# A change to a kernel

A Trainium2 kernel in raw Bass. Each change is traced through the code before it is run; then its result is given, and at the end why.

## The inputs

From the reference program:

~~~python
D_MODEL = 1024
BATCH = 1
SEQ = 512
DEPTH = 2
N_MIXERS = 2
N_RET_LAYERS = (DEPTH + N_MIXERS - 1) // N_MIXERS
N_S5_LAYERS = DEPTH // N_MIXERS
N_MOD = 9
D_FF = 2816
RET_HEADS = 4
RET_QK_DIM = D_MODEL // RET_HEADS
RET_V_DIM = 2 * D_MODEL // RET_HEADS
RET_CHUNK = 128
ROPE_THETA = 10000.0
S5_GROUP = 16
S5_GROUPS = D_MODEL // S5_GROUP
S5_STATE = 64
DT_MIN = 0.001
DT_MAX = 0.1
NORM_EPS = 1e-6
GN_EPS = 1e-5
kernel_name = "hybrid_retention_s5_macaron_adaln"
_drawn_inputs = setup_inputs
def setup_inputs(seed: int = 0) -> dict:
    key = jax.random.key(seed)
    ks = jax.random.split(key, 20)
    D, f32 = D_MODEL, jnp.float32
    G, P, K = S5_GROUPS, S5_STATE, S5_GROUP
    nrm = lambda k, shape, s: jax.random.normal(k, shape, f32) * s
    x = nrm(ks[0], (BATCH, SEQ, D), 1.0)
    c = nrm(ks[1], (BATCH, D), 1.0)
    positions = jnp.broadcast_to(jnp.arange(SEQ, dtype=jnp.int32), (BATCH, SEQ))
    ada_w = nrm(ks[2], (DEPTH, D, N_MOD * D), 0.5 * D ** -0.5)
    ada_b = nrm(ks[3], (DEPTH, N_MOD * D), 0.01)
    norm_g = 1.0 + nrm(ks[4], (DEPTH, 3, D), 0.02)
    ffn_w_in = nrm(ks[5], (DEPTH, 2, D, 2 * D_FF), D ** -0.5)
    ffn_w_out = nrm(ks[6], (DEPTH, 2, D_FF, D), D_FF ** -0.5)
    ret_in_w = 2 * RET_HEADS * RET_QK_DIM + 2 * RET_HEADS * RET_V_DIM
    ret_w_in = nrm(ks[7], (N_RET_LAYERS, D, ret_in_w), D ** -0.5)
    ret_w_out = nrm(ks[8], (N_RET_LAYERS, RET_HEADS * RET_V_DIM, D), (RET_HEADS * RET_V_DIM) ** -0.5)
    s5_a_re = -0.5 + nrm(ks[9], (N_S5_LAYERS, G, P), 0.01)
    s5_a_im = jnp.broadcast_to(math.pi * jnp.arange(P, dtype=f32), (N_S5_LAYERS, G, P))
    s5_b_re = nrm(ks[10], (N_S5_LAYERS, G, P, K), (2 * K) ** -0.5)
    s5_b_im = nrm(ks[11], (N_S5_LAYERS, G, P, K), (2 * K) ** -0.5)
    s5_c_re = nrm(ks[12], (N_S5_LAYERS, G, K, P), (2 * P) ** -0.5)
    s5_c_im = nrm(ks[13], (N_S5_LAYERS, G, K, P), (2 * P) ** -0.5)
    s5_d = nrm(ks[14], (N_S5_LAYERS, D), 1.0)
    s5_log_dt = jax.random.uniform(ks[15], (N_S5_LAYERS, G), f32,
                                   math.log(DT_MIN), math.log(DT_MAX))
    s5_w_glu = nrm(ks[16], (N_S5_LAYERS, D, 2 * D), D ** -0.5)
    final_g = 1.0 + nrm(ks[17], (D,), 0.02)
    return {"x": x, "c": c, "positions": positions,
            "ada_w": ada_w, "ada_b": ada_b, "norm_g": norm_g,
            "ffn_w_in": ffn_w_in, "ffn_w_out": ffn_w_out,
            "ret_w_in": ret_w_in, "ret_w_out": ret_w_out,
            "s5_a_re": s5_a_re, "s5_a_im": s5_a_im,
            "s5_b_re": s5_b_re, "s5_b_im": s5_b_im,
            "s5_c_re": s5_c_re, "s5_c_im": s5_c_im,
            "s5_d": s5_d, "s5_log_dt": s5_log_dt, "s5_w_glu": s5_w_glu,
            "final_g": final_g}
def setup_inputs(seed=0):
    import zlib
    import numpy as np
    out = dict(_drawn_inputs(seed))
    spreads = {}
    factors = {'ada_b': 4.287,
     'norm_g': 5.491,
     's5_a_re': 64.0,
     's5_a_im': 63.312,
     's5_b_re': 64.0,
     's5_b_im': 64.0,
     's5_c_re': 64.0,
     's5_c_im': 64.0,
     's5_log_dt': 64.0,
     'final_g': 8.185}
    for name, (base, spread) in spreads.items():
        noise = np.random.default_rng([zlib.crc32(name.encode()), seed]).standard_normal(out[name].shape)
        drawn = base * np.exp(spread * noise) if base else spread * noise
        out[name] = __import__('jax').numpy.asarray(drawn.astype(out[name].dtype))
    for name, factor in factors.items():
        out[name] = (out[name] * factor).astype(out[name].dtype)
    return out
~~~

## The kernel

This version passes the check below. Parts that the changes do not touch are left out, as marked.

~~~python
from contextlib import ExitStack, contextmanager
import numpy as np
import concourse.bass as bass
from concourse import mybir
F32 = mybir.dt.float32
F32R = mybir.dt.float32r
I32 = mybir.dt.int32
ALU = mybir.AluOpType
ACT = mybir.ActivationFunctionType
P = 128
D = 1024
L = 512
KT = D // P
TT = L // P
FF = 2816
FT = FF // P
N_MOD = 9
HEADS = 4
DV = 2 * D // HEADS
CW = 256
NORM_EPS = 1e-6
GN_EPS = 1e-5
FFN_PAIRS = FT // 2
# ... lines 24 to 26 left out
C_FFN = [0, 66, 100, 142]
C_RET = 34
C_RET_OUT = C_RET + 6 * HEADS
C_GLU = 134
N_CHUNKS = 176
ADA_W = 512
# ... lines 33 to 39 stand in the diff
GB = P // SK
REC = 4 * D
R_WIN, R_MT, R_YS, R_CT, R_ST = 0, D, 2 * D, 3 * D, 3 * D + D // 2
# ... lines 43 to 47 left out
COL_G = 2 * N_MOD * KT
COL_FG = COL_G + 6 * KT
COL_D = COL_FG + KT
# ... lines 51 to 53 left out
        self.eng, self.sem, self.n, self.i, self.per = eng, sem, 0, None, 0
# ... lines 55 to 60 left out
    def wait(self):
        self.eng.wait_ge(self.sem, self.value())
# ... lines 63 to 71 left out
def build(nc, ins, out):
    pos_d = ins["positions"]
    ctx = ExitStack()
    with ctx:
        def sem(name):
            return ctx.enter_context(nc.semaphore(name))
# ... lines 78 to 80 left out
        def sb(name, shape, dt=F32, at=None):
            size = 4 * int(np.prod(shape[1:]))
            if at is None:
                at = place["end"]
                place["end"] = (at + size + 31) // 32 * 32
                assert place["end"] <= nc.sbuf_usable_end, (name, place["end"])
            return nc.alloc_sbuf_tensor_at(name, shape, dt, offset=at)
        HB = 4 * KT * L
        h_at = place["end"]
# ... lines 90 to 96 left out
        s_buf = sb("s_buf", [P, 2, L])
# ... lines 98 to 100 left out
        ident = sb("ident", [P, P])
        ones = sb("ones", [P, 1])
        ones_d = sb("ones_d", [P, 1])
        mods = sb("mods", [P, 2 * N_MOD * KT])
        par = sb("par", [P, 3 * N_MOD * KT])
        csil = sb("csil", [P, KT])
        scale1 = sb("scale1", [P, KT])
        coef = sb("coef", [P, KT])
        ms = sb("ms", [P, TT])
        rstd = sb("rstd", [P, TT])
        mhalf = sb("mhalf", [P, TT])
# ... lines 112 to 115 left out
        sgn, cmask = s5_const[:, 0:1], s5_const[:, 1:1 + NC]
        rho = sb("rho", [P, G])
        g_at = place["end"]
# ... lines 119 to 125 stand in the diff
        pz_at = place["end"]
        pw1, pw2 = sb("pw1", [P, G, SC + 1]), sb("pw2", [P, G, SC + 1])
        pwx1, pwx2 = sb("pwx1", [P, G, SC]), sb("pwx2", [P, G, SC])
# ... lines 129 to 139 left out
        win_out = sb("win_out", [P, D], F32, g_at + 18 * 4 * L)
        lag_out = sb("lag_out", [SK, GB, P], F32, g_at + 20 * 4 * L)
# ... lines 142 to 144 left out
        tb = [sb("tb0", [P, REC], F32, h_at), sb("tb1", [P, REC], F32, h_at + HB)]
        tb += [sb(f"tb{2 + k}", [P, REC], F32, g_at + k * HB) for k in range(4)]
        tables = [*tb, tb[2], tb[3]]
        u = sb("u", [P, KT, L], F32, g_at + 4 * HB)
# ... lines 149 to 152 left out
        x_sb = sb("x_sb", [P, KT, L])
# ... lines 154 to 163 left out
        q_hi, q_lo = g_hi[:, RT + TT:RT + TT + 2, :], g_lo[:, RT + TT:RT + TT + 2, :]
        slots = [s_buf[:, 0], s_buf[:, 1], sq[:, 0], sq[:, 1]]
        gy = [s_buf[:, 0], s_buf[:, 1]]
        y_in = [sq[:, 0], sq[:, 1]]
        x_spill = nc.dram_tensor("x_spill", [P, KT, L], F32, kind="Internal").ap()
        rec = nc.dram_tensor("s5_rec", [KT, P, REC], F32, kind="Internal").ap()
        u_dram = nc.dram_tensor("u_dram", [KT, SC, P, NC], F32, kind="Internal").ap()
        y_dram = nc.dram_tensor("y_dram", [KT, SC, P, NC], F32, kind="Internal").ap()
        ps = ctx.enter_context(nc.psum_tensor("ps", [P, 8, L], F32))
# ... lines 173 to 179 left out
        ada_used, ada_acc_done, ada_summed, mods_done = (
            sem("ada_used"), sem("ada_acc_done"), sem("ada_summed"), sem("mods_done"))
        x_half, tile_done, value_half, stat_part = sem("x_half"), sem("tile_done"), sem("value_half"), sem("stat_part")
        x_done, sq_done, acc_done, stat_done = sem("x_done"), sem("sq_done"), sem("acc_done"), sem("stat_done")
        ms_done, rstd_done, rbc_done = sem("ms_done"), sem("rstd_done"), sem("rbc_done")
        xn_done, hf_done, h_hi_done, h_lo_done = sem("xn_done"), sem("hf_done"), sem("h_hi_done"), sem("h_lo_done")
        silu_done, prod_done, g_hi_done, g_lo_done = (
# ... lines 187 to 192 stand in the diff
        silu_g_done = sem("silu_g_done")
        v_hi_done, v_lo_done = sem("v_hi_done"), sem("v_lo_done")
        score_done, masked, s_hi_done, s_lo_done = sem("score_done"), sem("masked"), sem("s_hi_done"), sem("s_lo_done")
# ... lines 196 to 223 left out
        def _(sp):
# ... lines 225 to 232 left out
            def ffn(f):
                n0 = C_FFN[f]
                a_in, a_out = ADA_AT[f]
                def q_of(Q):
                    return (0, Q + ADA_FIRST) if f == 0 else (1, Q - 14)
                def in_pair(i, n, first, ada):
                    if not first:
                        load(n, 0, ffn_in[f][:, :, bass.ds(i * CW, CW)])
# ... lines 241 to 248 stand in the diff
                        if i == 0:
                            sp.wait_ge(h_lo_done, (HK[NORM_OF[f]] + 1) * KT)
# ... lines 251 to 257 left out
                                sp.wait_ge(c_used, i - 1)
                            sp.dma_start(c_raw[:], ins["s5_c"][i - 1]).then_inc(c_in, 16)
# ... lines 260 to 266 stand in the diff
                with sp.Fori(0, 2) as j:
                    n, k = j * 6 + (n0 + 2 * FFN_PAIRS), 0
                    for dp in range(2):
# ... lines 270 to 272 left out
                        if a_out is not None:
                            Q = j * 2 + (a_out + dp)
                            load_ada(Q, *q_of(Q))
            def retention():
                def head_chunk(h, k):
                    at = (h * CW, h * CW + D, h * DV + 2 * D, h * DV + (2 * D + CW),
                          h * DV + 4 * D, h * DV + (4 * D + CW))[k]
# ... lines 280 to 284 left out
                def head(h):
                    head_chunk(h, 2)
                    head_chunk(h, 3)
                    sp.wait_ge(masked, h * TT + 1)
                    sp.dma_start(decay[:], ins["decay"][bass.ds(h, 1), :, :].rearrange("a p n -> (a p) n")
                                 ).then_inc(decay_in, 16)
                    sp.dma_start(rec[bass.ds(h * 2, 2), :, R_MT:R_MT + D], ins["s5_zero"]).then_inc(rec_zeroed, 16)
# ... lines 292 to 296 left out
                sp.dma_start(x_spill, x_sb[:]).then_inc(spill_done, 16)
# ... lines 298 to 309 left out
                sp.dma_start(x_sb[:], x_spill).then_inc(back_done, 16)
# ... lines 311 to 335 left out
            sp.dma_start(par[:], ins["par"]).then_inc(par_in, 16)
            for pr in range(2):
                sp.dma_start(x_sb[:, 2 * pr:2 * pr + 2], ins["x_t"][:, 2 * pr:2 * pr + 2]).then_inc(x_in[pr], 16)
# ... lines 339 to 346 left out
            retention()
            ffn(1)
# ... lines 349 to 358 stand in the diff
            nc.gpsimd.memset(ones[:], 1.0).then_inc(consts, 1)
            nc.gpsimd.memset(mhalf[:], -0.5).then_inc(consts, 1)
            nc.gpsimd.memset(ones_d[:], 1.0 / D).then_inc(consts, 1)
            nc.gpsimd.memset(rho[:], float(np.e)).then_inc(consts_e, 1)
            pool.wait_ge(consts, 4)
            nc.gpsimd.affine_select(out=ident[:], in_=ident[:], compare_op=ALU.not_equal, fill=1.0, base=0,
                                    pattern=[[-1, P]], channel_multiplier=1).then_inc(consts, 1)
            def norm(k):
                pool.wait_ge(ms_done, k + 1)
                nc.gpsimd.tensor_tensor(rstd[:], ms[:], mhalf[:], ALU.pow).then_inc(rstd_done, 1)
            def retention():
                with pool.Fori(0, HEADS) as h:
                    for I in range(TT):
                        pool.wait_ge(gn_var, h * TT + (I + 1))
                        nc.gpsimd.tensor_tensor(gn[:, I % 2, 1:2], gn[:, I % 2, 0:1], mhalf[:, 0:1],
                                                ALU.pow).then_inc(gn_rstd, 1)
            def s5():
                pool.wait_ge(params_in, 32)
                pool.wait_ge(mods_done, MODS_NEED[5])
# ... lines 378 to 380 left out
                for b in range(KT):
# ... lines 382 to 384 left out
                    nc.gpsimd.tensor_tensor(decays[:].rearrange("p (g c) -> p g c", c=NC),
                                            rho[:, gs].unsqueeze(2).broadcast_to([P, GB, NC]),
                                            cmask.unsqueeze(1).broadcast_to([P, GB, NC]),
                                            ALU.mult).then_inc(decays_done, 1)
# ... lines 389 to 398 left out
            norm(5)
            norm(6)
        @block.scalar
        def _(act):
            st = Steps(act, act_steps)
            copy = lambda o, i: nc.scalar.activation(o, i, ACT.Copy)
            def split_hi(n, k, r=8):
                act.wait_ge(w_landed[k % 2], landed(n, k))
                act.wait_ge(w_used, n)
                copy(w_hi[k % 2][:, 0:HALF, :], w_raw[k % 2][:, 0:HALF, :]).then_inc(w_hi_half, 1)
                copy(w_hi[k % 2][:, HALF:r, :], w_raw[k % 2][:, HALF:r, :]).then_inc(w_hi_done, 1)
            def norm(k, shift, plain=None):
                for t in range(KT):
                    act.wait_ge(xn_done, 1 + KT * k + t + 1)
                    if plain is None:
                        nc.scalar.activation(h_hi[:, t], slots[t % 4], ACT.Identity,
                                             bias=mods[:, shift + t:shift + t + 1]).then_inc(h_hi_done, 1)
                    elif plain == "u":
                        nc.scalar.activation(u[:, t].rearrange("p (j c) -> p c j", j=SC),
                                             slots[t % 4].rearrange("p (c j) -> p c j", j=SC), ACT.Identity,
                                             bias=mods[:, shift + t:shift + t + 1],
                                             scale=scale1[:, t:t + 1]).then_inc(hf_done, 1)
                        if t:
# ... lines 422 to 433 stand in the diff
                              u[:, t].rearrange("p (j c) -> p j c", j=SC)).then_inc(u_out[t], 16)
            def us_load(t):
# ... lines 436 to 443 left out
            def first_tables(j):
                if j == 0:
                    act.wait_ge(tabs_out, 64)
                    act.wait_ge(win_stored, 16 * KT)
                    act.wait_ge(lag_stored, 16 * KT * SC)
# ... lines 449 to 479 stand in the diff
                    n = i * 2 + n0
                    if not begun:
                        split_hi(n + 1, 1)
                    act.wait_ge(w_used, n + 2)
                    act.wait_ge(g_lo_done, i + (FFN_PAIRS * f + 1))
                    nc.scalar.activation(s_buf[:], ps[:, 0:2], ACT.Silu).then_inc(silu_done, 1)
                    if b is not None:
                        win_copy(b)
                    split_hi(n + 2, 0)
                    act.wait_ge(prod_done, i + (FFN_PAIRS * f + 2))
                    copy(g_hi[:, bass.ds(i * 2, 2), :], s_buf[:]).then_inc(g_hi_done, 1)
                    if b is not None:
                        lag_copy(b)
                        lag_store(b)
                if f == 2:
                    for i in range(ADA_IN):
# ... lines 496 to 498 left out
                        in_pair(i, i - 1 if 0 < i <= KT else None)
                elif f == 0:
                    for i in range(WAVE_AT + 1):
                        in_pair(i, begun=i == 0)
# ... lines 503 to 505 left out
                    nc.scalar.activation(small["tn"], small["x"], ACT.Tanh, scale=0.5).then_inc(wave_done, 1)
# ... lines 507 to 512 left out
                out_phase(n0 + 2 * FFN_PAIRS, FFN_OUT, OUT_PAIRS * (SUB[f] + 1), last,
                          then=(None, tables_store, first_tables, None)[f])
            def win_copy(b):
# ... lines 516 to 518 left out
                copy(win_out[:], ps[:, 4:6].rearrange("p a n -> p (a n)")).then_inc(win_copied, 1)
                act.wait_ge(win_copied, b + 1)
                act.dma_start(rec[b, :, R_WIN:R_WIN + D], win_out[:]).then_inc(win_stored, 16)
            def lag_copy(b):
# ... lines 523 to 528 left out
                copy(lag_out[:], ps[0:SK, 6:8].rearrange("p a (g n) -> p (a g) n", n=P)).then_inc(lag_copied, 1)
# ... lines 530 to 536 left out
            def retention():
# ... lines 538 to 541 left out
                with act.Fori(0, HEADS) as h:
                    n = h * 6 + C_RET
                    split_hi(n + 2, 2)
                    for k in range(2):
                        act.wait_ge(rot_done, h * 2 + (k + 1))
                        copy((q_hi, k_hi)[k][:, 0:2, :], s_buf[:]).then_inc(rot_hi_done, 1)
# ... lines 548 to 562 left out
                    act.wait_ge(s_lo_done, h * TT + TT)
                    act.wait_ge(o_turned, h * TT + (TT + 1))
# ... lines 565 to 568 left out
                    for pr in range(2):
                        act.wait_ge(gated, h * 2 + (pr + 1))
                        copy(g_hi[:, bass.ds(h * TT + 2 * pr, 2), :], o_t[:, 2 * pr:2 * pr + 2, :]).then_inc(a_hi_done, 1)
# ... lines 572 to 576 left out
            def turned_output(h, I):
                act.wait_ge(o_turned, h * TT + (I + 2))
                copy(o_t[:, :, I * P:(I + 1) * P], ps[:, 3].rearrange("p (t n) -> p t n", t=TT)).then_inc(o_t_done, 1)
            def scores_hi(h, I):
                act.wait_ge(masked, h * TT + (I + 2))
                W = (I + 1) * P
                copy(s_hi[:, 0:W], s_buf[:, 1, 0:W]).then_inc(s_hi_done, 1)
            def s5():
# ... lines 585 to 588 left out
                def y_hi(b):
                    act.wait_ge(yt_in[b % 2], 16 * (b // 2 + 1))
                    copy(h_hi[:, b], y_in[b % 2]).then_inc(a5_hi, 1)
# ... lines 592 to 604 left out
                for dp in range(OUT_PAIRS):
# ... lines 606 to 610 left out
                    A(s_buf[:], ps[:, GLU_GATE[dp % 2]], ACT.Sigmoid).then_inc(gate_done, 1)
# ... lines 612 to 618 left out
            for pr in range(2, OUT_PAIRS):
                act.dma_start(x_sb[:, 2 * pr:2 * pr + 2], ins["x_t"][:, 2 * pr:2 * pr + 2]).then_inc(x_in[pr], 16)
# ... lines 621 to 625 left out
            nc.scalar.activation(csil[:], par[:, COL_C:COL_C + KT], ACT.Silu).then_inc(csil_done, 1)
            for pr in range(OUT_PAIRS):
                act.wait_ge(x_in[pr], 16)
                nc.scalar.activation(squares[:, 2 * pr:2 * pr + 2], x_sb[:, 2 * pr:2 * pr + 2],
                                     ACT.Square).then_inc(sq_done, 1)
            for k in range(2):
                act.wait_ge(w_landed[k], 16)
                copy(w_hi[k][:], w_raw[k][:]).then_inc(w_hi_done, 1)
            for t in range(KT):
                act.wait_ge(mods_ready, t + 1)
                act.wait_ge(xn_done, 1 + t + 1)
                nc.scalar.activation(h_hi[:, t], slots[t % 4], ACT.Identity, bias=mods[:, t:t + 1]).then_inc(h_hi_done, 1)
            ffn(0)
            norm(1, 3 * KT)
            retention()
            out_phase(C_RET_OUT, RET_OUT, OUT_PAIRS * 2, begun=True)
            norm(2, 6 * KT)
            ffn(1)
            act.wait_ge(tabs_out, 64)
            norm(3, 9 * KT)
            ffn(2)
            split_hi(C_GLU + 1, 1)
            norm(4, 12 * KT, "u")
# ... lines 649 to 655 stand in the diff
            V = nc.vector
            def split_lo(n, k, r=8):
                dve.wait_ge(w_hi_half, n + 2)
# ... lines 659 to 663 left out
            def ada_terms(raw, c0, into, first):
                for t in range(raw.shape[1]):
                    c = csil[:, c0 + t:c0 + t + 1]
                    if first and t == 0:
                        st(V.tensor_scalar(into, raw[:, t], c, None, ALU.mult))
                    else:
                        st.wait()
                        st(V.scalar_tensor_tensor(out=into, in0=raw[:, t], scalar=c, in1=into,
                                                  op0=ALU.mult, op1=ALU.add))
# ... lines 673 to 680 left out
            def ada_bias(Q):
                dve.wait_ge(ada_summed, Q + (ADA_FIRST + 1))
                at = bass.ds(Q * 4 + 4 * ADA_FIRST, 4)
                V.tensor_tensor(mods[:, at], ps[:, 6, 0:4], par[:, at], ALU.add).then_inc(mods_done, 1)
            def add_square(pair, t):
                dve.wait_ge(sq_done, 2 * pair + t - 3)
                st.wait()
                st(V.tensor_tensor(acc[:], acc[:], sq[:, t], ALU.add))
            def sum_done():
# ... lines 690 to 706 stand in the diff
                dve.wait_ge(rbc_done, k + 1)
                shift = (l * N_MOD + 3 * s) * KT
                st.wait()
                for t in range(KT):
                    if t >= 2:
                        if kind == "h":
                            norm_lo(k, t - 2, shift)
# ... lines 714 to 723 stand in the diff
                        V.tensor_tensor(slots[t % 4], x_sb[:, t], ps[:, 5], ALU.mult).then_inc(xn_done, 1)
# ... lines 725 to 730 stand in the diff
            def norm_lo(k, t, shift):
                dve.wait_ge(h_hi_done, HK[k] * KT + t + 1)
                V.scalar_tensor_tensor(out=h_lo[:, t], in0=slots[t % 4], scalar=mods[:, shift + t:shift + t + 1],
                                       in1=raw_f32(h_hi[:, t]), op0=ALU.add, op1=ALU.subtract).then_inc(h_lo_done, 1)
            def begin():
                st(V.memset(acc[:], 0.0))
                for pr in range(OUT_PAIRS):
                    dve.wait_ge(sq_done, pr + 1)
                    for t in range(2):
                        st.wait()
                        st(V.tensor_tensor(acc[:], acc[:], squares[:, 2 * pr + t], ALU.add))
# ... lines 742 to 774 left out
                dve.wait_ge(stat_done, 1)
                V.tensor_scalar(ms[:], ps[:, 4, 0:TT], 1.0 / D, NORM_EPS, ALU.mult, ALU.add).then_inc(ms_done, 1)
# ... lines 777 to 791 left out
                dve.sem_inc(mods_done, ADA_FIRST)
            def set_coef(l, s, factor, need):
                dve.wait_ge(mods_done, need)
# ... lines 795 to 802 left out
            def out_phase(n0, chunks, pair0, last=False, ada=None, begun=False, slot=None):
                m = len(chunks)
                def body(j, last, begun=False):
                    n = j * (2 * m) + n0
                    for dp in range(2):
                        for c in range(m):
                            k = dp * m + c
                            if not (last and k == 2 * m - 1) and not (begun and k == 0):
                                split_lo(n + (k + 1), k + 1, chunks[(c + 1) % m])
                            if ada is not None and c == 1:
                                ada_step(j * 2 + (ada + dp))
                            if slot is not None:
                                slot(j, dp * m + c)
                        pair = j * 2 + (pair0 + dp)
                        dve.wait_ge(tile_done, pair - TILES_LESS[pair0 // OUT_PAIRS])
                        residual(j, dp, 0)
                        add_square(pair, 0)
                        dve.wait_ge(w_used, n + (k + 2))
                        residual(j, dp, 1)
                        if ada is not None:
                            ada_bias(j * 2 + (ada + dp))
                        if (j, dp) != (1, 1):
                            add_square(pair, 1)
                        sum_done()
                body(0, False, begun)
                body(1, last)
            def ffn(f, last=False):
                n0 = C_FFN[f]
                a_in, a_out = ADA_AT[f]
                def in_pair(i, ada, early=None, parts=(None, None, None), begun=False):
                    n = i * 2 + n0
                    if not begun:
                        split_lo(n + 1, 1)
                    if ada:
                        ada_step(i + a_in)
                    if early:
                        early(i - 1)
                    if parts[0]:
                        parts[0]()
                    split_lo(n + 2, 0)
                    if parts[1]:
                        parts[1]()
                    dve.wait_ge(w_used, n + 3)
                    dve.wait_ge(silu_done, i + (FFN_PAIRS * f + 2))
                    V.tensor_tensor(s_buf[:], s_buf[:], ps[:, 2:4], ALU.mult).then_inc(prod_done, 1)
                    if ada:
                        ada_bias(i + a_in)
                    dve.wait_ge(g_hi_done, i + (FFN_PAIRS * f + 1))
                    V.tensor_tensor(g_lo[:, bass.ds(i * 2, 2), :], s_buf[:], raw_f32(g_hi[:, bass.ds(i * 2, 2), :]),
                                    ALU.subtract).then_inc(g_lo_done, 1)
                    if parts[2]:
                        parts[2]()
                ada = a_in is not None
                if f == 0:
                    by_pair = ((None, None, None), (s5_angles, s5_halves, None), (None, None, s5_rotation),
                               (s5_decay, s5_factors, s5_turns), (s5_power(0), s5_power(1), s5_power(2)),
# ... lines 859 to 865 stand in the diff
                    for i in range(ADA_IN):
                        if i == KT + 1:
                            dve.wait_ge(lag_done, KT)
                        in_pair(i, False, s5_lag_rows if 0 < i <= KT else None)
                        if i < KT:
                            s5_inputs(i)
# ... lines 872 to 878 stand in the diff
            tt = lambda o, a, b, op: st(V.tensor_tensor(o, a, b, op))
            ts = lambda o, a, x, y, f, g: st(V.tensor_scalar(o, a, x, y, f, g))
            M, A_, Sb = ALU.mult, ALU.add, ALU.subtract
# ... lines 882 to 993 left out
            def s5_double(j, k):
# ... lines 995 to 998 left out
                if k == 0:
                    if j == 0:
                        dve.wait_ge(w_used, C_FFN[1] + 2 * FFN_PAIRS + 1)
# ... lines 1002 to 1063 left out
            def reduce_turns(ang, cnt):
                turn, magic = 2 * np.pi, 1.5 * 2.0 ** 23
                parts, rest = [], turn
# ... lines 1067 to 1082 left out
            def angles():
# ... lines 1084 to 1094 left out
                V.tensor_scalar(sq[:, 1], sq[:, 1], float(np.float32(np.pi / 2)), None, ALU.add).then_inc(ang_done, 1)
            def retention():
# ... lines 1097 to 1099 left out
                with st.loop(HEADS, 12 + 8) as h:
# ... lines 1101 to 1137 left out
                    dve.wait_ge(o_t_done, h * TT + (TT + 1))
                    for pr, gate in enumerate((s_buf, sq)):
                        dve.wait_ge(silu_g_done, h * 2 + (pr + 2))
                        V.tensor_tensor(o_t[:, 2 * pr:2 * pr + 2, :], o_t[:, 2 * pr:2 * pr + 2, :], gate[:],
                                        ALU.mult).then_inc(gated, 1)
# ... lines 1143 to 1153 left out
            def normed(h, I):
# ... lines 1155 to 1162 left out
                V.tensor_scalar(gn[:, I % 2, 0:1], bn[:, 1, 1:2], GN_EPS, None, ALU.add).then_inc(gn_var, 1)
                dve.wait_ge(gn_rstd, E + 1)
                dve.wait_ge(o_turned, E + 1)
                V.tensor_scalar(o_n, pv, bn[:, 1, 0:1], gn[:, I % 2, 1:2],
                                ALU.subtract, ALU.mult).then_inc(o_normed, 1)
# ... lines 1168 to 1253 left out
            norm(1, 0, 1)
# ... lines 1255 to 1257 left out
            out_phase(C_RET_OUT, RET_OUT, OUT_PAIRS * 2, begun=True)
            norm(2, 0, 2)
            ffn(1)
            norm(3, 1, 0)
            ffn(2)
            norm(4, 1, 1, "u")
# ... lines 1264 to 1270 stand in the diff
                nc.tensor.matmul(o, wl, xh, start=start, stop=False)
                nc.tensor.matmul(o, wh, xl, start=False, stop=False)
                return nc.tensor.matmul(o, wh, xh, start=False, stop=stop)
            def chunk_by_tile(n, k, xh, xl, r0, r, bank, first, half):
                pe.wait_ge(w_lo_half, n + 2)
                s = k % 2
                for c in range(2):
                    o = ps[:, bank[c] if isinstance(bank, tuple) else bank + c]
                    for t in range(r):
                        if c == 0 and t == HALF:
                            pe.wait_ge(w_lo_done, n + 2)
                        m = mm3(o, w_hi[s][:, t, c * P:(c + 1) * P], w_lo[s][:, t, c * P:(c + 1) * P],
                                xh[:, r0 + t], xl[:, r0 + t], first and t == 0, t == r - 1)
# ... lines 1284 to 1310 left out
            def ada_sum(Q):
                pe.wait_ge(ada_acc_done, Q + (ADA_FIRST + 1))
                pe.wait_ge(mods_done, Q + ADA_FIRST)
                for c in range(4):
                    m = nc.tensor.matmul(ps[:, 6, c:c + 1], ada_acc[:, c * P:(c + 1) * P], ones[:, 0:1],
                                         start=True, stop=True)
                m.then_inc(ada_summed, 1)
            def sum_squares(k):
                pe.wait_ge(acc_done, OUT_PAIRS * (k + 1) + 1)
                for t in range(TT):
                    m = nc.tensor.matmul(ps[:, 4, t:t + 1], acc[:, t * P:(t + 1) * P], (ones_d if k else ones)[:, 0:1],
                                         start=True, stop=True)
                if k:
                    m.then_inc(stat_part, 1)
                    pe.wait_ge(sq_done, 2 * OUT_PAIRS * k + OUT_PAIRS)
                    for t in range(TT):
                        m = nc.tensor.matmul(ps[:, 5, t:t + 1], sq[:, 1, t * P:(t + 1) * P], ones_d[:, 0:1],
                                             start=True, stop=True)
                m.then_inc(stat_done, 1)
            def spread_roots(k):
                pe.wait_ge(rstd_done, k + 1)
# ... lines 1332 to 1335 left out
            def begin():
# ... lines 1337 to 1350 left out
                sum_squares(0)
# ... lines 1352 to 1355 left out
                for t in range(KT):
# ... lines 1357 to 1360 left out
                    for k in range(2):
                        for c in range(2):
                            at = slice(c * P, (c + 1) * P)
                            m = mm3(ps[:, 2 * k + c], w_hi[k][:, t, at], w_lo[k][:, t, at], h_hi[:, t], h_lo[:, t],
# ... lines 1365 to 1386 stand in the diff
                        for c, r in enumerate(chunks):
                            k = dp * m + c
                            if heads:
                                pe.wait_ge(a_lo_done, 1 + HEADS * (c + 1))
                            if c == m - 1 and g_all is not None:
                                pe.wait_ge(g_lo_done, g_all)
                            if c == m - 1:
# ... lines 1394 to 1401 stand in the diff
                hk = HK[NORM_OF[f]] * KT
                def in_pair(i, ada, b=None):
                    pe.wait_ge(silu_done, i + (FFN_PAIRS * f + 1))
                    first_chunk(i * 2 + n0, 0, 0, hk)
                    if b is not None:
                        turn_inputs(b)
                    pe.wait_ge(prod_done, i + (FFN_PAIRS * f + 1))
                    chunk(i * 2 + (n0 + 1), 1, h_hi, h_lo, 0, 8, 2, True, True)
                    if b is not None:
                        lags(b)
                    if ada:
                        ada_sum(i + a_in)
                if f == 2:
                    for i in range(ADA_IN):
                        in_pair(i, False, i - 1 if 0 < i <= KT else None)
# ... lines 1417 to 1427 stand in the diff
                    pe.wait_ge(win_copied, b)
                for g in range(GB):
                    m = nc.tensor.transpose(ps[:, 4 + g // 4, (g % 4) * P:(g % 4 + 1) * P],
                                            xs[:, g].rearrange("p j k -> p (j k)"), ident[:])
                m.then_inc(xs_turned, 1)
            def lags(b):
# ... lines 1434 to 1438 left out
                for g in range(GB):
# ... lines 1440 to 1442 left out
                    m = nc.tensor.matmul(ps[0:SK, bank, at:at + SK], ident[0:SK, 0:SK], d_diag[:, b * GB + g],
                                         start=False, stop=True)
                m.then_inc(lag_done, 1)
            def retention():
                hk = HK[1] * KT
                with pe.Fori(0, HEADS) as h:
                    n = h * 6 + C_RET
                    first_chunk(n, 0, 0, hk)
                    pe.wait_ge(o_t_done, h * TT + 1)
# ... lines 1452 to 1492 left out
            def weighted(h, I):
                pe.wait_ge(s_lo_done, h * TT + (I + 1))
# ... lines 1495 to 1498 left out
            def turn(h, I):
                pe.wait_ge(o_normed, h * TT + (I + 1))
                pe.wait_ge(o_t_done, h * TT + (I + 1))
# ... lines 1502 to 1504 left out
            def scores(h, I):
                Q = slice(I * P, (I + 1) * P)
# ... lines 1507 to 1572 left out
            norm(1)
            retention()
            out_phase(C_RET_OUT, RET_OUT, OUT_PAIRS * 2, g_hi, g_lo, heads=True)
            norm(2)
            ffn(1)
            norm(3)
            ffn(2)
            norm(4)
# ... lines 1581 to 1587 stand in the diff
TILES_LESS = {1: 3, 2: 3, 3: 3, 4: 3, 6: 7}
HK = {0: 0, 1: 1, 2: 2, 3: 3, 5: 4}
MODS_NEED = {0: 4, 1: 18, 2: 18, 3: 32, 4: 36, 5: 36}
def landed(n, k):
    return (n - k % 2) * 8 + 16
_INS = ["x_t", "par", "ada_first", "positions", "ada_w", "ffn_w_in", "ffn_w_out", "ret_w_in", "ret_w_out",
        "s5_a", "s5_b", "s5_c", "s5_diag", "s5_log_dt", "s5_w_glu"]
PERM = (np.arange(KT)[:, None, None] * P + np.arange(GB)[None, None, :] * SK + np.arange(SK)[None, :, None]).reshape(D)
def lay_out(inputs):
    a = {n: np.asarray(v) for n, v in inputs.items()}
    r = dict(a)
    wide = lambda w, parts, axis: np.concatenate(
        [np.take(p, PERM, axis) for p in np.split(w, parts, axis)], axis)
    r["x_t"] = a["x"][0][:, PERM].T.reshape(KT, P, L).transpose(1, 0, 2)
    r["ada_w"] = wide(a["ada_w"], N_MOD, 2)
    r["ada_first"] = r["ada_w"][0][:, :2 * D].reshape(KT, P, 2, KT, P).transpose(3, 1, 0, 2, 4)
    r["par"] = np.concatenate([t.reshape(-1, P) for t in (
        wide(a["ada_b"], N_MOD, 1), a["norm_g"][..., PERM], a["final_g"][PERM], a["s5_d"][..., PERM], a["c"])], 0).T
# ... lines 1606 to 1645 left out
~~~

## The check

Each version is built for the chip and then run in the instruction-level simulator with its race detector on. The run must end, and the outputs must be finite and agree with the reference within bounds. A version can fail by a data race, a semaphore race, a deadlock, NaN or inf, wrong values, a read of memory that it has not written, or a refusal by the build. The simulator fills memory that was never written with NaN and refuses most reads of bytes that still belong to an earlier tile. The race detector takes semaphore waits and drains, with what follows from them, as order. Queue order serves between TensorE's matmuls and transposes, except in the row-tile case below; on another engine it does not order a compute instruction's write after an earlier compute instruction's read, whatever the distance. It also counts as data races, when nothing orders them, two engines on one PSUM bank and 32-partition quadrant, reads included; two matmuls from different row tiles of one tiling mode into one bank and quadrant; and two Pool instructions in which different Q7 cores both read or both write the same 16 partitions, the cores being counted from each operand's start partition. A wait on an engine's compute instruction covers its earlier compute instructions. Most reads of SBUF or PSUM bytes last written under another tensor's name are refused, padding included.

## Change 1, to the kernel above

~~~diff
--- before.py
+++ after.py
@@ -33,7 +33,7 @@
 ADA_FIRST = 4
 HF = {4: 0, 6: KT}
 ADA_IN = FFN_PAIRS - 1
-ADA_AT = {0: (0, 10), 1: (14, 24), 2: (None, 28), 3: (None, None)}
+ADA_AT = {0: (-1, 10), 1: (14, 24), 2: (None, 28), 3: (None, None)}
 G, NS, SK = 64, 64, 16
 SC = P // SK
 NC = L // SC
@@ -119,7 +119,7 @@
         g_hi = sb("g_hi", [P, FT, L], F32R)
         gl_at = place["end"]
         g_lo = sb("g_lo", [P, FT, L], F32R)
-        x_tok = sb("x_tok", [P, TT, D], F32, g_at)
+        x_tok = sb("x_tok", [P, TT, D], F32, h_at)
         squares = sb("squares", [P, KT, L], F32, g_at)
         ada_first = sb("ada_first", [P, KT, KT, 2, P], F32, g_at + HB)
         sm = sb("sm", [P, len(SMALL), G], F32, g_at + 5 * HB)
@@ -187,6 +187,7 @@
             sem("silu_done"), sem("prod_done"), sem("g_hi_done"), sem("g_lo_done"))
         spill_done, back_done = sem("spill_done"), sem("back_done")
         y_turned, y_copied, stored = sem("y_turned"), sem("y_copied"), sem("stored")
+        y_last, scaled_act, scaled_dve = sem("y_last"), sem("scaled_act"), sem("scaled_dve")
         dve_steps, act_steps = sem("dve_steps"), sem("act_steps")
         ang_done, trig_done, rot_in = sem("ang_done"), sem("trig_done"), sem("rot_in")
         rot_done, rot_hi_done, rot_lo_done = sem("rot_done"), sem("rot_hi_done"), sem("rot_lo_done")
@@ -241,8 +242,6 @@
                         load(n + 1, 1, ffn_in[f][:, :, bass.ds(i * CW + FF, CW)])
                     if ada:
                         load_ada(i + a_in, *q_of(i + a_in))
-                if f == 0:
-                    in_pair(0, 0, True, True)
                 if f == 2:
                     for i in range(ADA_IN):
                         in_pair(i, i * 2 + n0, False, False)
@@ -260,7 +259,7 @@
                 else:
                     with sp.Fori(1 if f == 0 else 0, ADA_IN) as i:
                         in_pair(i, i * 2 + n0, False, a_in is not None)
-                in_pair(ADA_IN, n0 + 2 * ADA_IN, False, False)
+                in_pair(ADA_IN, n0 + 2 * ADA_IN, False, f == 0)
                 if f == 2:
                     sp.wait_ge(lag_done, KT)
                     sp.wait_ge(ys_stored, 16 * KT)
@@ -349,10 +348,12 @@
             ffn(2)
             s5()
             ffn(3)
-            sp.wait_ge(y_copied, KT)
             out_v = out.rearrange("b (t p) n -> p (b t) n", p=P)
-            sp.dma_start(out_v, x_tok[:]).then_inc(stored, 16)
-            sp.wait_ge(stored, 16)
+            for i in range(TT // 2):
+                for scaled, t in ((scaled_dve, i), (scaled_act, TT // 2 + i)):
+                    sp.wait_ge(scaled, i + 1)
+                    sp.dma_start(out_v[:, t], x_tok[:, t]).then_inc(stored, 16)
+            sp.wait_ge(stored, 16 * TT)
         @block.gpsimd
         def _(pool):
             nc.gpsimd.memset(ident[:], 0.0).then_inc(consts, 1)
@@ -422,12 +423,22 @@
                             u_store(k, t - 1)
                         if t >= 4:
                             us_load(t - 4)
-                    else:
-                        nc.scalar.activation(slots[t % 4], slots[t % 4], ACT.Identity,
-                                             scale=par[:, COL_FG + t:COL_FG + t + 1]).then_inc(hf_done, 1)
-                        act.wait_ge(y_turned, t + 1)
-                        copy(x_tok[:, :, t * P:(t + 1) * P],
-                             ps[:, t % 2, :].rearrange("p (t n) -> p t n", t=TT)).then_inc(y_copied, 1)
+            def final_gain(t):
+                if t >= 2:
+                    act.wait_ge(y_turned, t - 1)
+                nc.scalar.activation(s_buf[:, t % 2], x_sb[:, t], ACT.Identity,
+                                     scale=par[:, COL_FG + t:COL_FG + t + 1]).then_inc(hf_done, 1)
+            def final_copy(t):
+                act.wait_ge(y_turned, t + 1)
+                copy(x_tok[:, :, t * P:(t + 1) * P],
+                     ps[:, 6 + t % 2, :].rearrange("p (t n) -> p t n", t=TT)).then_inc(y_copied, 1)
+            def final_scale():
+                act.wait_ge(y_copied, KT - 1)
+                act.wait_ge(y_last, 1)
+                act.wait_ge(rstd_done, 7)
+                for t in range(TT // 2, TT):
+                    nc.scalar.activation(x_tok[:, t], x_tok[:, t], ACT.Identity,
+                                         scale=rstd[:, t:t + 1]).then_inc(scaled_act, 1)
             def u_store(k, t):
                 act.wait_ge(hf_done, HF[k] + t + 1)
                 act.dma_start(u_dram[t].rearrange("j p c -> p j c"),
@@ -449,31 +460,38 @@
                     act.wait_ge(ys_stored, 16 * KT)
                     for b in range(2):
                         act.dma_start(tables[b][:], rec[b]).then_inc(tb_in[b], 16)
-            def square(pair, tile):
+            def square(pair, tile, then=None):
                 act.wait_ge(x_half, pair + 2)
                 act.wait_ge(acc_done, pair + 1)
                 nc.scalar.activation(sq[:, 0:1], x_sb[:, bass.ds(tile, 1)], ACT.Square).then_inc(sq_done, 1)
+                if then:
+                    then(tile)
                 act.wait_ge(x_done, pair + 2)
                 nc.scalar.activation(sq[:, 1:2], x_sb[:, bass.ds(tile + 1, 1)], ACT.Square).then_inc(sq_done, 1)
-            def out_phase(n0, chunks, pair0, last=False, begun=False, then=None):
+                if then:
+                    then(tile + 1)
+            def out_phase(n0, chunks, pair0, final=False, begun=False, then=None):
                 m = len(chunks)
-                def body(j, last, begun=False):
+                def body(j, begun=False):
                     n = j * (2 * m) + n0
                     for dp in range(2):
                         for c in range(m):
                             k = dp * m + c
-                            if not (last and k == 2 * m - 1) and not (begun and k == 0):
+                            if not (final and j and k == 2 * m - 1) and not (begun and k == 0):
                                 nr = chunks[(c + 1) % m]
                                 split_hi(n + (k + 1), k + 1, nr)
-                        square(j * 2 + (pair0 + dp), j * 4 + 2 * dp)
-                if last or begun or then:
+                            if final and c == 1 and j * 2 + dp:
+                                for t in range(2):
+                                    final_copy(j * 4 + 2 * dp - 2 + t)
+                        square(j * 2 + (pair0 + dp), j * 4 + 2 * dp, final_gain if final else None)
+                if final or begun or then:
                     for j in range(2):
-                        body(j, last and j == 1, begun and j == 0)
+                        body(j, begun and j == 0)
                         if then:
                             then(j)
                 else:
                     with act.Fori(0, 2) as j:
-                        body(j, False)
+                        body(j)
             def ffn(f, last=False):
                 n0 = C_FFN[f]
                 def in_pair(i, b=None, begun=False):
@@ -649,7 +667,8 @@
             s5()
             norm(5, 15 * KT)
             ffn(3, True)
-            norm(6, 0, "out")
+            final_copy(KT - 2)
+            final_scale()
         @block.vector
         def _(dve):
             st = Steps(dve, dve_steps)
@@ -690,17 +709,12 @@
                 st.wait()
                 dve.sem_inc(acc_done, 1)
             def norm(k, l, s, kind="h"):
-                if kind != "out":
-                    dve.wait_ge(mods_done, MODS_NEED[k])
-                    c = (l * N_MOD + 3 * s + 1) * KT
-                    g = COL_G + (3 * l + s) * KT
-                    st(V.scalar_tensor_tensor(out=scale1[:], in0=mods[:, c:c + KT], scalar=1.0, in1=par[:, g:g + KT],
-                                              op0=ALU.add, op1=ALU.mult))
-                dve.wait_ge(stat_part, k)
-                st(V.tensor_scalar(ms[:], ps[:, 4, 0:TT], NORM_EPS, None, ALU.add))
-                st.wait()
-                dve.wait_ge(stat_done, k + 1)
-                V.tensor_tensor(ms[:], ms[:], ps[:, 5, 0:TT], ALU.add).then_inc(ms_done, 1)
+                dve.wait_ge(mods_done, MODS_NEED[k])
+                c = (l * N_MOD + 3 * s + 1) * KT
+                g = COL_G + (3 * l + s) * KT
+                st(V.scalar_tensor_tensor(out=scale1[:], in0=mods[:, c:c + KT], scalar=1.0, in1=par[:, g:g + KT],
+                                          op0=ALU.add, op1=ALU.mult))
+                mean_square(k)
                 st(V.memset(acc[:], 0.0))
                 if kind == "u":
                     split_lo(C_GLU + 1, 1)
@@ -714,10 +728,8 @@
                     if t >= 4:
                         if kind == "h":
                             dve.wait_ge(h_lo_done, HK[k] * KT + t - 3)
-                        elif kind == "u":
+                        else:
                             dve.wait_ge(hf_done, HF[k] + t - 3)
-                        else:
-                            dve.wait_ge(y_turned, t - 3)
                     if kind == "h":
                         norm_mult(t)
                     else:
@@ -725,6 +737,23 @@
                 if kind == "h":
                     norm_lo(k, KT - 2, shift)
                     norm_lo(k, KT - 1, shift)
+            def mean_square(k):
+                dve.wait_ge(stat_part, k)
+                st(V.tensor_scalar(ms[:], ps[:, 4, 0:TT], NORM_EPS, None, ALU.add))
+                st.wait()
+                dve.wait_ge(stat_done, k + 1)
+                V.tensor_tensor(ms[:], ms[:], ps[:, 5, 0:TT], ALU.add).then_inc(ms_done, 1)
+            def final_norm(k):
+                mean_square(k)
+                dve.wait_ge(y_turned, KT)
+                t = KT - 1
+                V.tensor_copy(x_tok[:, :, t * P:(t + 1) * P],
+                              ps[:, 6 + t % 2, :].rearrange("p (t n) -> p t n", t=TT)).then_inc(y_last, 1)
+                dve.wait_ge(y_last, 1)
+                dve.wait_ge(y_copied, KT - 1)
+                dve.wait_ge(rstd_done, k + 1)
+                for t in range(TT // 2):
+                    V.tensor_scalar(x_tok[:, t], x_tok[:, t], rstd[:, t:t + 1], None, ALU.mult).then_inc(scaled_dve, 1)
             def norm_mult(t):
                 V.scalar_tensor_tensor(out=slots[t % 4], in0=x_sb[:, t], scalar=scale1[:, t:t + 1], in1=ps[:, 5],
                                        op0=ALU.mult, op1=ALU.mult).then_inc(xn_done, 1)
@@ -859,7 +888,7 @@
                                (s5_power(3), s5_power(4), s5_power(5)), (s5_power(6), s5_power(7), s5_reversed(0)),
                                (s5_reversed(1), s5_signed, None))
                     for i, parts in enumerate(by_pair):
-                        in_pair(i, ada, parts=parts, begun=i == 0)
+                        in_pair(i, ada and i > 0, parts=parts, begun=i == 0)
                     with st.loop(ADA_IN - len(by_pair), 8, len(by_pair)) as i:
                         in_pair(i, ada)
                 elif f == 2:
@@ -872,7 +901,7 @@
                 else:
                     with st.loop(ADA_IN, 8 if ada else 0) as i:
                         in_pair(i, ada)
-                in_pair(ADA_IN, False)
+                in_pair(ADA_IN, f == 0)
                 set_coef(f // 2, 2 * (f % 2), 0.5, (14, 28, 32, 36)[f])
                 out_phase(n0 + 2 * FFN_PAIRS, FFN_OUT, OUT_PAIRS * (SUB[f] + 1), last, a_out,
                           slot=s5_table if f == 1 else None)
@@ -1264,7 +1293,7 @@
             s5()
             norm(5, 1, 2)
             ffn(3, True)
-            norm(6, 0, 0, "out")
+            final_norm(6)
         @block.tensor
         def _(pe):
             def mm3(o, wh, wl, xh, xl, start, stop):
@@ -1365,22 +1394,20 @@
                                     t == 0, t == KT - 1)
                         if t == KT - 1:
                             m.then_inc(w_used, 1)
-                ada_sum(0)
-            def norm(k, kind="h"):
+            def norm(k):
                 sum_squares(k)
                 spread_roots(k)
-                if kind == "out":
-                    for t in range(KT):
-                        pe.wait_ge(hf_done, HF[k] + t + 1)
-                        if t >= 2:
-                            pe.wait_ge(y_copied, t - 1)
-                        for j in range(TT):
-                            m = nc.tensor.transpose(ps[:, t % 2, j * P:(j + 1) * P],
-                                                    slots[t % 4][:, j * P:(j + 1) * P], ident[:])
-                        m.then_inc(y_turned, 1)
-            def out_phase(n0, chunks, pair0, xh, xl, ada=None, g_all=None, heads=False):
+            def final_turn(t):
+                pe.wait_ge(hf_done, HF[6] + t + 1)
+                if t >= 2:
+                    pe.wait_ge(y_copied, t - 1)
+                for j in range(TT):
+                    m = nc.tensor.transpose(ps[:, 6 + t % 2, j * P:(j + 1) * P],
+                                            s_buf[:, t % 2, j * P:(j + 1) * P], ident[:])
+                m.then_inc(y_turned, 1)
+            def out_phase(n0, chunks, pair0, xh, xl, ada=None, g_all=None, heads=False, final=False):
                 m = len(chunks)
-                with pe.Fori(0, 2) as j:
+                def body(j):
                     n = j * (2 * m) + n0
                     for dp in range(2):
                         pe.wait_ge(x_done, j * 2 + (pair0 + dp))
@@ -1394,8 +1421,17 @@
                                 chunk_by_tile(n + k, k, xh, xl, 8 * c, r, 2 * dp, False, tile_done)
                             else:
                                 chunk(n + k, k, xh, xl, 8 * c, r, 2 * dp, c == 0, False)
+                            if final and c == 0 and j * 2 + dp:
+                                for t in range(2):
+                                    final_turn(j * 4 + 2 * dp - 2 + t)
                         if ada is not None:
                             ada_sum(j * 2 + (ada + dp))
+                if final:
+                    for j in range(2):
+                        body(j)
+                else:
+                    with pe.Fori(0, 2) as j:
+                        body(j)
             def ffn(f):
                 n0 = C_FFN[f]
                 a_in, a_out = ADA_AT[f]
@@ -1417,11 +1453,11 @@
                 else:
                     with pe.Fori(1 if f == 0 else 0, ADA_IN) as i:
                         in_pair(i, a_in is not None)
-                in_pair(ADA_IN, False)
+                in_pair(ADA_IN, f == 0)
                 pe.wait_ge(silu_done, FFN_PAIRS * (f + 1) + 1)
                 pe.wait_ge(g_lo_done, FFN_PAIRS * (f + 1))
                 out_phase(n0 + 2 * FFN_PAIRS, FFN_OUT, OUT_PAIRS * (SUB[f] + 1), g_hi, g_lo, a_out,
-                          FFN_PAIRS * (f + 1) + 1)
+                          FFN_PAIRS * (f + 1) + 1, final=f == 3)
             def turn_inputs(b):
                 pe.wait_ge(xs_done, b + 1)
                 if b:
@@ -1581,7 +1617,9 @@
             s5()
             norm(5)
             ffn(3)
-            norm(6, "out")
+            final_turn(KT - 2)
+            sum_squares(6)
+            final_turn(KT - 1)
 NORM_OF = {0: 0, 1: 2, 2: 3, 3: 5}
 SUB = {0: 0, 1: 2, 2: 3, 3: 5}
 HALF = KT // 2
~~~

### Trace

1. Hunks in order.
 - `ADA_AT[0]` becomes (-1, 10).
 - `x_tok` moves from `g_at` to `h_at`.
 - New semaphores are `y_last`, `scaled_act` and `scaled_dve`.
 - SP drops `in_pair(0, 0, True, True)`, and its last pair loads ada when f is 0.
 - The output store becomes four DMAs.
 - ScalarE gains `final_gain`, `final_copy` and `final_scale`, with `then` in `square`. Its `out_phase` takes `final`.
 - VectorE splits out `mean_square` and adds `final_norm`. Its ada work in f=0 shifts by one pair.
 - TensorE drops `ada_sum(0)` in `begin` and adds `final_turn` (banks 6 and 7). Its final out phase is unrolled.

2. Ada indices. Before, Q = i for i = 0..9. Now Q = i-1 for i = 1..10, which is again 0..9.
 - SP: `Fori(1, ADA_IN)` loads Q 0..8 and the last pair loads 9. The out phase then starts at 10.
 - VectorE: `ada and i > 0` skips pair 0. Pairs 1..9 take 0..8, and `in_pair(ADA_IN, f == 0)` takes 9.
 - TensorE: its loop also starts at 1, and its last pair does `ada_sum(9)`.
 No index is skipped or repeated. The dropped SP call had `first` true, so it loaded only ada and no weight chunk is lost.

3. Can the ada chain block? At pair 1 TensorE waits `ada_acc_done` 5 and `mods_done` 4. VectorE does `ada_step(0)` at the start of pair 1, and the 4 comes from `dve.sem_inc(mods_done, ADA_FIRST)`. Then `ada_bias(0)` waits `ada_summed` 5 and brings `mods_done` to 5. At pair 10, `ada_sum(9)` waits 14 and 13, and `ada_bias(9)` gives 14. `set_coef` needs 14 for f=0, and it comes after that pair. The out phase adds four more, 18, which is `MODS_NEED[1]`. The norm-0 gate sits in mods tiles 16..23, so Q 0 and 1 suffice. The bodies of `load_ada` and `ada_step` are left out; as functions of Q they receive the same sequence. `st` counts eight steps fewer before the loop and eight more after it, while the loop's declared 8 per trip still matches.

4. `x_tok` placement. It needs 4·1024·4 = 16384 bytes, exactly `HB`, the size between `tb[0]` and `tb[1]` at `h_at`. Is that region still read when the first copy lands? The last reader of `h_hi` as matmul input is chunk 21 of ffn(3)'s in phase. `final_copy(0)` waits `y_turned` 1, a TensorE increment issued after all of those. TensorE completes its matmuls in order, so they are finished. VectorE's `norm_lo` reads precede g_lo and `x_half`, which ScalarE has waited for. Closed.

5. Out phase of ffn(3), with m = 3 and q = 2j+dp.
 - q=0: ScalarE squares tile 0, runs gain(0) into `s_buf[:, 0]`, then after `x_done` squares tile 1 and runs gain(1). Does VectorE still read `s_buf` for g_lo? `x_half` comes from a VectorE residual later than the g_lo subtraction, and a wait covers earlier instructions. No conflict. The `residual` body is left out.
 - q=1: after chunk c=0 TensorE does `final_turn(0)`, waiting `hf_done` 9, then `final_turn(1)`, waiting 10. `HF[6]` is 8, and norm 4's "u" gave exactly 8. ScalarE at c=1 has split chunk c=2, then copies tiles 0 and 1 on `y_turned` 1 and 2. Gain(2) waits `y_turned` 1 and gain(3) waits 2.
 - q=2: turn(2) waits `y_copied` 1 and turn(3) waits 2. Bank 6 was copied before its rewrite, and so was bank 7.
 - q=3: turns 4 and 5 wait 3 and 4, and copies 4 and 5 follow. Gain(6) needs `y_turned` 5 and gain(7) needs 6, both already reached.

6. Is there a cycle between the copies and the splits? ScalarE at c=1 waits for chunk c=0 through `w_used`, then for the turns. Before them TensorE needs the previous pair's gains, which ScalarE issued in the previous `square`, and from q=2 on also the copies that ScalarE issued at the previous q. Chunk c=1 was split at c=0. At c=2 the split waits on chunk c=1, which TensorE reaches after the turns. Progress holds for each q.

7. Banks. The matmuls use banks 0..3, the statistics use 4 and 5, and the turns use 6 and 7. In ffn(3) both ada entries are None, so no `ada_sum` touches bank 6. Earlier readers of 6 and 7 on VectorE are ordered through `x_half`, then ScalarE, then `hf_done`. Separate banks keep the transposes' `first_mm` from clearing an open accumulation's bits, since the Trainium skill's PSUM page confines that clearing to one bank.

8. Tail. TensorE does turn(6), waiting `hf_done` 15 and `y_copied` 5, then `sum_squares(6)`, then turn(7), waiting 16 and 6. Copies 0..5 supply the 6. `sum_squares` waits `acc_done` 29 and `sq_done` 52, produced as before. VectorE waits `stat_part` 6 and `stat_done` 7, then sets `ms_done` 7, and Pool's `norm(6)` gives `rstd_done` 7. Old readers of `rstd` finished through `rbc_done`. VectorE copies bank 7 after `y_turned` 8, while ScalarE copies bank 6 after `y_turned` 7. ScalarE's read of bank 7 for tile 5 precedes turn(7) by `y_copied` 6, so the two readers are ordered.

9. The in-place scaling crosses engines. VectorE waits `y_last` 1, `y_copied` 7 and `rstd_done` 7 before rows 0 and 1. ScalarE waits the same three before rows 2 and 3. `y_copied` totals 7, since tile 7 goes through `y_last`. Its own copies are covered by waits too, so no read rests on queue order.

10. Values. `ps[:, 4, t]` takes `acc[:, t*P...]` as stationary operand, so tokens lie on partitions, as in `x_tok[:, t]`. The result is x·g transposed, times rstd, with EPS added once. That equals the norm. The feature order in `x_tok` is unchanged.

11. Stores. SP pairs `scaled_dve` i+1 with t=i, and `scaled_act` i+1 with t=2+i. All four rows are covered. The one wait on `stored` is 64, the full sum, so no partial count is trusted. `out_v[:, t]` and `x_tok[:, t]` are both [128, 1024].

12. Removed producers. Norm 6 no longer increments `xn_done` or `rbc_done`, and none of the printed waits need those values. The old `y_copied` KT wait on SP is gone. ScalarE's fourth positional argument `last` is now `final`, true only for `ffn(3, True)`. The unrolled loops receive plain integers. Operands are legal: fp32 transposes into PSUM, and PSUM reads only by ScalarE and VectorE.

13. Weighing: nothing found fails. The riskiest new access is ScalarE's overwrite of `s_buf[:, t % 2]` while TensorE transposes from it, closed by `act.wait_ge(y_turned, t - 1)`. Next is `x_tok` over `h_hi`, closed by `act.wait_ge(y_turned, t + 1)`. The remaining doubt lies in the left-out bodies of `residual` and `load_ada`. The forecast is a pass.

Verdict before the run: it passes the check (chance of passing: 88 in 100).

### Result

The version passed the check. It also gave the right result on a Trainium2 chip.

## Why change 1 passed

A near version failed with a data race:

~~~text
PsumBankConflict: PSUM bank conflict (core 0): Activation READ(ps) and the earlier PE WRITE(ps) both use PSUM bank 5, partitions 0-31, and nothing orders them: the earlier instruction is PE instruction #9752 and engine Activation is only synchronized with PE instructions through #9744.
Prior Instruction I-11333 :  PE Matmult out=[dt.float32@ps_set+2563:[[4096, 128], [1, 1]]] in=[dt.float32@ones_d_63_set:[[1, 128], [1, 1]], dt.float32@sq_59_set+896:[[1024, 128], [1, 128]]] start_tensor_calc=True stop_tensor_calc=True tile_size=(128, 128) tile_position=(0, 0)  update:S[stat_done]++1
[cut]
~~~

From that version to this one (the hunks that bear on the fault; 2 others are left out):

~~~diff
--- before.py
+++ after.py
@@ -432,5 +432,5 @@
                 act.wait_ge(y_turned, t + 1)
                 copy(x_tok[:, :, t * P:(t + 1) * P],
-                     ps[:, 5 + t % 2, :].rearrange("p (t n) -> p t n", t=TT)).then_inc(y_copied, 1)
+                     ps[:, 6 + t % 2, :].rearrange("p (t n) -> p t n", t=TT)).then_inc(y_copied, 1)
             def final_scale():
                 act.wait_ge(y_copied, KT - 1)
@@ -748,5 +749,5 @@
                 t = KT - 1
                 V.tensor_copy(x_tok[:, :, t * P:(t + 1) * P],
-                              ps[:, 5 + t % 2, :].rearrange("p (t n) -> p t n", t=TT)).then_inc(y_last, 1)
+                              ps[:, 6 + t % 2, :].rearrange("p (t n) -> p t n", t=TT)).then_inc(y_last, 1)
                 dve.wait_ge(y_last, 1)
                 dve.wait_ge(y_copied, KT - 1)
@@ -1402,5 +1403,5 @@
                     pe.wait_ge(y_copied, t - 1)
                 for j in range(TT):
-                    m = nc.tensor.transpose(ps[:, 5 + t % 2, j * P:(j + 1) * P],
+                    m = nc.tensor.transpose(ps[:, 6 + t % 2, j * P:(j + 1) * P],
                                             s_buf[:, t % 2, j * P:(j + 1) * P], ident[:])
                 m.then_inc(y_turned, 1)
~~~

The easiest place to break is TensorE's tail: `final_turn(KT - 2)`, `sum_squares(6)`, `final_turn(KT - 1)`. ScalarE's `final_copy(6)` waits only `act.wait_ge(y_turned, t + 1)`, that is 7. This covers turn(6) but not the eight statistics matmuls issued after it, four into bank 4 and four into bank 5. The copy is therefore safe only if it reads another bank. `ps[:, 6 + t % 2, :]` puts tile 6 in bank 6 and tile 7 in bank 7, apart from both.

The near version had `5 + t % 2`, so tile 6 lay in bank 5. Its message names exactly that: a `ps` read by Activation against PE #9752, output at 2563 = 5·512 + 3, the last bank-5 matmul, which carries `stat_done`. ScalarE was synchronized only through #9744, eight instructions earlier, which fits turn(6)'s last transpose. That the read was `final_copy(6)` is likely, since the message does not print it.

The deciding rule is in the message, and the Trainium skill's PSUM page agrees: two engines may not be on one bank and quadrant together, so accesses must be ordered by bank. The three printed hunks move all three users of the bank together: ScalarE's copy, VectorE's copy and TensorE's transposes. The near version on a chip: not run.

The turns' and copies' reuse of a bank is held by `pe.wait_ge(y_copied, t - 1)`.

The trace in hindsight. The forecast was right. Step 7 decided it, by listing matmuls in banks 0..3, statistics in 4 and 5 and turns in 6 and 7; step 8 supplied the order around `sum_squares(6)`. Recounted: 29, 52, the `hf_done` waits 9 to 16, `y_copied` 7, ada Q 0..9 and 16384 bytes all hold. Step 8 did not say that copy 6 and the statistics matmuls are unordered and safe only by bank, and step 13 ranked the `s_buf` overwrite above it. Steps 3, 5 and 8 leaned on left-out bodies: `ada_step`, `residual`, `spread_roots`. The pass settles those doubts for the simulator, and the chip run gave the right result.

To carry over. When transposes are interleaved with other matmuls and another engine copies them out, list the banks of every matmul issued after the one that the copy waits for. If one shares the copy's bank and quadrant, the wait does not cover it.
